# A change to a kernel

A Trainium2 kernel in Tile. Each change is traced through the code before it is run; then its result is given, and at the end why.

## The inputs

From the reference program:

~~~python
D_MODEL = 1024
BATCH = 1
SEQ = 256
DEPTH = 2
HEAD_DIM = 64
N_ATTN_HEADS = 8
N_KV_GROUPS = 2
GQA_RATIO = N_ATTN_HEADS // N_KV_GROUPS
ATTN_WIDTH = N_ATTN_HEADS * HEAD_DIM
N_MLP_GROUPS = 8
MLP_WIDTH = N_MLP_GROUPS * HEAD_DIM
MIX_WIDTH = ATTN_WIDTH + MLP_WIDTH
KV_WIDTH = N_KV_GROUPS * HEAD_DIM
N_BRANCH = 3
GATE_WIDTH = N_ATTN_HEADS * N_BRANCH
IN_SIZES = [ATTN_WIDTH] + [KV_WIDTH] * 6 + [GATE_WIDTH, MLP_WIDTH, MLP_WIDTH]
IN_WIDTH = ATTN_WIDTH + 6 * KV_WIDTH + GATE_WIDTH + 2 * MLP_WIDTH
ROT_DIM = HEAD_DIM // 4
ROPE_THETA = 500000.0
CMP_LEN = 32
CMP_STRIDE = 16
CMP_HIDDEN = 256
SEL_LEN = 64
N_SELECT = 16
WINDOW = 512
Q_BLOCK = 128
CHUNK = 128
D_FF = 2816
CONV_WIDTH = 3
PLE_DIM = 256
NORM_EPS = 1e-6
NEG = -1e30
FORCED = 1e9
kernel_name = "hybrid_nsa_gmlp_convffn_trunk"
_drawn_inputs = setup_inputs
def setup_inputs(seed: int = 0) -> dict:
    key = jax.random.key(seed)
    ks = jax.random.split(key, 32)
    L = DEPTH
    def nrm(k, shape, scale):
        return jax.random.normal(k, shape, dtype=jnp.float32) * scale
    def gain(k, shape):
        return 1.0 + nrm(k, shape, 0.05)
    return {
        "x": nrm(ks[0], (BATCH, SEQ, D_MODEL), 1.0),
        "p": nrm(ks[1], (DEPTH, BATCH, SEQ, PLE_DIM), 1.0),
        "pre_mix_g": gain(ks[2], (L, D_MODEL)),
        "w_in": nrm(ks[3], (L, D_MODEL, IN_WIDTH), D_MODEL ** -0.5),
        "cmp_pe": nrm(ks[4], (L, 2, CMP_LEN, HEAD_DIM), 0.1),
        "cmp_w1": nrm(ks[5], (L, 2, CMP_LEN * HEAD_DIM, CMP_HIDDEN), (CMP_LEN * HEAD_DIM) ** -0.5),
        "cmp_b1": nrm(ks[6], (L, 2, CMP_HIDDEN), 0.02),
        "cmp_w2": nrm(ks[7], (L, 2, CMP_HIDDEN, HEAD_DIM), CMP_HIDDEN ** -0.5),
        "cmp_b2": nrm(ks[8], (L, 2, HEAD_DIM), 0.02),
        "gmlp_ln_g": gain(ks[9], (L, MLP_WIDTH)),
        "gmlp_ln_b": nrm(ks[10], (L, MLP_WIDTH), 0.02),
        "gmlp_ws": nrm(ks[11], (L, N_MLP_GROUPS, CHUNK, CHUNK), 0.5 * CHUNK ** -0.5),
        "gmlp_bs": 1.0 + nrm(ks[12], (L, N_MLP_GROUPS, CHUNK), 0.1),
        "attn_out_g": gain(ks[13], (L, ATTN_WIDTH)),
        "mlp_out_g": gain(ks[14], (L, MLP_WIDTH)),
        "w_o": nrm(ks[15], (L, MIX_WIDTH, D_MODEL), MIX_WIDTH ** -0.5),
        "post_mix_g": gain(ks[16], (L, D_MODEL)),
        "pre_ffn_g": gain(ks[17], (L, D_MODEL)),
        "w_up": nrm(ks[18], (L, D_MODEL, 2 * D_FF), D_MODEL ** -0.5),
        "conv_w": nrm(ks[19], (L, CONV_WIDTH, 2 * D_FF), CONV_WIDTH ** -0.5),
        "conv_b": nrm(ks[20], (L, 2 * D_FF), 0.02),
        "w_down": nrm(ks[21], (L, D_FF, D_MODEL), D_FF ** -0.5),
        "post_ffn_g": gain(ks[22], (L, D_MODEL)),
        "ple_norm_g": gain(ks[23], (L, D_MODEL)),
        "w_ple_gate": nrm(ks[24], (L, D_MODEL, D_MODEL), D_MODEL ** -0.5),
        "w_ple_proj": nrm(ks[25], (L, PLE_DIM, D_MODEL), PLE_DIM ** -0.5),
    }
def setup_inputs(seed=0):
    import zlib
    import numpy as np
    out = dict(_drawn_inputs(seed))
    spreads = {}
    factors = {'cmp_b1': 3.416, 'gmlp_ln_g': 5.071, 'gmlp_ln_b': 23.874, 'ple_norm_g': 7.337}
    for name, (base, spread) in spreads.items():
        noise = np.random.default_rng([zlib.crc32(name.encode()), seed]).standard_normal(out[name].shape)
        drawn = base * np.exp(spread * noise) if base else spread * noise
        out[name] = __import__('jax').numpy.asarray(drawn.astype(out[name].dtype))
    for name, factor in factors.items():
        out[name] = (out[name] * factor).astype(out[name].dtype)
    return out
~~~

## The kernel

This version passes the check below. Parts that the changes do not touch are left out, as marked.

~~~python
from contextlib import ExitStack
import numpy as np
import concourse.bass as bass
import concourse.tile as tile
from concourse import mybir
from concourse._compat import with_exitstack
F32 = mybir.dt.float32
F32R = mybir.dt.float32r
BF = mybir.dt.bfloat16
AF = mybir.ActivationFunctionType
ALU = mybir.AluOpType
P = 128
L = 2
S = 256
D = 1024
# ... lines 16 to 21 left out
C_KV = list(range(512, 768)) + list(range(768, 896)) + list(range(1024, 1152))
C_Q = QCOLS
C_V = list(range(896, 1024)) + list(range(1152, 1280)) + [1280 + c for c in GCOLS]
C_U = list(range(1304, 1816))
C_G = list(range(1816, 2328))
PAR = {}
_o = 0
for _n, _w in (("bs", 8), ("pe", 32), ("b1", 4), ("conv_w", 132), ("conv_b", 44), ("w2", 256), ("b2", 128)):
    PAR[_n] = (_o, _w)
    _o += _w
# ... lines 32 to 34 left out
for _n, _w in (("pre_mix", 1024), ("ln_g", 512), ("ln_b", 512), ("mlp_out", 512), ("attn_out", 512),
               ("post_mix", 1024), ("pre_ffn", 1024), ("post_ffn", 1024), ("ple", 1024)):
    ROW[_n] = (_o, _w)
    _o += _w
NROW = _o
CST = {}
_o = 0
for _n, _w in (("cos", 32), ("sin", 32), ("ccos", 16), ("csin", 16), ("mask", 256), ("cmask", 32),
               ("cones", 32), ("blk", 8), ("fold", 128), ("ident", 128)):
    CST[_n] = (_o, _w)
# ... lines 45 to 54 stand in the diff
TAIL = 3
FFN = []
_d = 0
for _f in range(NF):
    FFN.append(("up", _f))
    if _f >= LAG and (_f - LAG) % 2 == 1 and _d < 11 - TAIL:
        FFN.append(("down", _d))
        _d += 1
FFN += [("down", i) for i in range(_d, 11)]
CHUNKS += [(k, 2048) for k in FFN]
CHUNKS += [(("gate", n, i), 2048) for n in range(2) for i in range(2)]
NCH = len(CHUNKS)
CIDX = {c[0]: i for i, c in enumerate(CHUNKS)}
COFF = []
_o = 0
for _l in range(L):
    for _k, _w in CHUNKS:
        COFF.append(_o)
        _o += P * _w
WTOT = _o
# ... lines 75 to 80 stand in the diff
    E = ctx.enter_context
    keep = E(tc.tile_pool(name="keep", bufs=1))
    rawp = E(tc.tile_pool(name="rawp", bufs=RAW_BUFS))
    hlp = E(tc.tile_pool(name="hlp", bufs=HL_BUFS))
    parp = E(tc.tile_pool(name="parp", bufs=2))
    mp = E(tc.tile_pool(name="mp", bufs=M_BUFS))
    x1p = E(tc.tile_pool(name="x1p", bufs=1))
    sm = E(tc.tile_pool(name="sm", bufs=16))
    psp = E(tc.tile_pool(name="psp", bufs=8, space=bass.MemoryType.PSUM))
    E(tc.manual_schedule())
    cnt = [0]
    def nm(s):
        cnt[0] += 1
        return f"{s}_{cnt[0]}"
    def m(cols=512, dt=F32):
        return mp.tile([P, cols], dt, tag="m", name=nm("m"))
    def ps():
        return psp.tile([P, 512], F32, tag="ps", name=nm("ps"))
    def small(c=1):
        return sm.tile([P, c], F32, tag=f"s{c}", name=nm("s"), bufs=16 if c < 8 else 6 if c < 48 else 2)
    raws, hls = {}, {}
    st = {"dma": 0, "split": 0, "part": 0, "old": 0, "tick": 0}
# ... lines 103 to 105 left out
    def emit_dma(parts=1):
# ... lines 107 to 109 left out
        w = CHUNKS[i % NCH][1]
        r = rawp.tile([P, 2048], F32, tag="raw", name=nm("raw"))
# ... lines 112 to 117 left out
    def split_high(parts=2):
        i = st["split"]
        w = CHUNKS[i % NCH][1]
        if st["part"] == 0:
            hls[i] = hlp.tile([P, 2, 2048], F32R, tag="hl", name=nm("hl"))
        j = st["part"]
        a, b = j * w // parts, (j + 1) * w // parts
        nc.scalar.activation(hls[i][:, 0, a:b], raws[i][:, a:b], AF.Copy)
        pend.append((i, a, b, j == parts - 1))
# ... lines 127 to 139 left out
    def tick(every=2):
        st["tick"] += 1
        if st["tick"] % every == 0:
            if pend:
                split_low()
            if can_split():
                split_high()
    def wget(l, key):
        i = l * NCH + CIDX[key]
        while st["split"] <= i:
            assert can_split(), (key, st)
            split_high()
        while pend and pend[0][0] <= i:
            split_low()
        return hls[i]
    def wdone(l, *keys):
        for key in keys:
            finished.add(l * NCH + CIDX[key])
        while st["old"] in finished:
            hls.pop(st["old"])
            st["old"] += 1
# ... lines 161 to 168 left out
    def load_row(l, name):
        o, w = ROW[name]
        g = [m() for _ in range(w // 512)]
        for i, v in enumerate(g):
            nc.sync.dma_start(v, rows[l, o + i * 512:o + (i + 1) * 512].partition_broadcast(P))
        return g
# ... lines 175 to 177 left out
    for _ in range(RAW_BUFS - 1):
        emit_dma()
    pt = load_par(0)
    def C(n):
        o, w = CST[n]
        return cs[:, o:o + w]
    ident = C("ident")
    nhalf = keep.tile([P, 1], F32, name="nhalf")
    nc.vector.memset(nhalf, -0.5)
    X0 = keep.tile([P, 2, 8, S], F32R, name="X0")
    kT = keep.tile([P, 2, 2, 528], F32R, name="kT")
    def load_ws(l):
        ws = [m(), m()]
        for i in range(2):
            nc.sync.dma_start(ws[i], wsT[l, :, i * 512:(i + 1) * 512])
            v = ws[i].rearrange("p (g t) -> p g t", g=4)
            nc.gpsimd.affine_select(v, v, pattern=[[0, 4], [1, P]], compare_op=ALU.is_ge, fill=0.0,
                                    base=0, channel_multiplier=-1)
        return ws
# ... lines 197 to 206 left out
        nc.gpsimd.tensor_tensor(r, v, nhalf, op=ALU.pow)
        return r
    def xpose(src, X, k0, t):
        b = ps()
        for c in range(4):
            nc.tensor.transpose(b[:, c * P:(c + 1) * P], src[:, c * P:(c + 1) * P], ident)
        bv = b.rearrange("p (k t) -> p k t", k=4)
        hi = X[:, 0, k0:k0 + 4, t * P:(t + 1) * P]
        nc.scalar.activation(hi, bv, AF.Copy)
        nc.vector.tensor_tensor(X[:, 1, k0:k0 + 4, t * P:(t + 1) * P], bv, hi.bitcast(F32), op=ALU.subtract)
    def mm3(o, X, k, t, w, start, stop):
        xh = X[:, 0, k, t * P:(t + 1) * P]
        xl = X[:, 1, k, t * P:(t + 1) * P]
        nc.tensor.matmul(o, xh, w[0], start=start, stop=False)
        nc.tensor.matmul(o, xh, w[1], start=False, stop=False)
        nc.tensor.matmul(o, xl, w[0], start=False, stop=stop)
    def norm_stat(t):
        ss = small(2)
# ... lines 225 to 227 left out
    def gained(t, g):
        y = [m(), m()]
        for n in range(2):
            nc.vector.tensor_tensor(y[n], h[:, t, n * 512:(n + 1) * 512], g[n], op=ALU.mult)
        return y
    def xpose2(y, X, t):
        for n in range(2):
            xpose(y[n], X, 4 * n, t)
    def post_update(t, banks, gb):
        ss = small(2)
        tmp = [m(), m()]
        for n in range(2):
            square_mean(banks[n], ss[:, n:n + 1])
            nc.vector.tensor_tensor(tmp[n], banks[n], gb[n], op=ALU.mult)
        r = rstd_of(ss, 2)
        for n in range(2):
            hv = h[:, t, n * 512:(n + 1) * 512]
            nc.vector.scalar_tensor_tensor(hv, tmp[n], r, hv, op0=ALU.mult, op1=ALU.add)
    def rope(v, n, cos, sin, p=P):
        ab = m()[:p, :n * 32].rearrange("p (s n d) -> p s n d", s=2, n=n)
        a, b = ab[:, 0], ab[:, 1]
        nc.vector.tensor_tensor(a, v[:, :, 0:16], cos.unsqueeze(1).to_broadcast([p, n, 16]), op=ALU.mult)
        nc.vector.tensor_tensor(b[:, :, 0:8], v[:, :, 8:16], sin[:, 0:8].unsqueeze(1).to_broadcast([p, n, 8]),
                                op=ALU.mult)
        nc.vector.tensor_tensor(b[:, :, 8:16], v[:, :, 0:8], sin[:, 8:16].unsqueeze(1).to_broadcast([p, n, 8]),
                                op=ALU.mult)
        nc.vector.tensor_tensor(v[:, :, 0:16], a, b, op=ALU.add)
    def trans(o, ap):
        k = ap.shape[0]
        nc.tensor.transpose(o, ap, ident[:k, :k])
    def G(n):
        o, w = PAR[n]
        return pt[:, o:o + w]
    xpose2(gained(0, g_in), X0, 0)
    rs = [norm_stat(0), None]
    y_in = gained(1, g_in)
    rs[1] = norm_stat(1)
# ... lines 265 to 285 stand in the diff
            v = d4(z)
            nc.scalar.activation(v[:, :, 0, :], o.rearrange("p (n d) -> p n d", n=8), AF.Copy, scale=rs[t])
            rope(v[:, n0:, 0, :], 8 - n0, C("cos")[:, t * 16:(t + 1) * 16], C("sin")[:, t * 16:(t + 1) * 16])
            nc.vector.tensor_copy(v[:, :, 1, :], v[:, :, 0, :])
        def k_trans(t, z):
            b = ps()
            for c in range(4):
                trans(b[:, c * P:(c + 1) * P], z[:, c * P:(c + 1) * P])
            b2 = ps()
            for gi in range(2):
                for i, br in enumerate((0, 1) if t == 0 else (1, 0)):
                    c = 4 + br * 2 + gi
                    trans(b2[:, (gi * 2 + i) * P:(gi * 2 + i + 1) * P], z[:, c * P:(c + 1) * P])
            bv = b.rearrange("p (c t) -> p c t", c=4)
            nc.scalar.activation(F[0:64, :, t * P:(t + 1) * P], bv[0:64], AF.Copy)
            if t == 0:
# ... lines 302 to 308 stand in the diff
            nc.vector.tensor_tensor(kT[:, 1, :, o0:o0 + 256], b2v, hi.bitcast(F32), op=ALU.subtract)
        q2 = [None, None]
        def q_trans(t, z):
            q2[t] = [m(512, F32R), m(512, F32R)]
            bs = [ps(), ps()]
            for i in range(8):
                trans(bs[i // 4][:, (i % 4) * P:(i % 4 + 1) * P], z[:, i * P:(i + 1) * P])
            for half in range(2):
# ... lines 317 to 338 stand in the diff
            v = m()
            nc.scalar.activation(v, o, AF.Gelu_apprx_tanh, scale=rs[t])
            return v
        def gmlp_ln(t, v):
            bst = small(6)
            nc.vector.bn_stats(bst, v)
            mv = small(2)
            nc.vector.bn_aggr(mv, bst)
            ve = small()
            nc.vector.tensor_scalar(ve, mv[:, 1:2], EPS, None, op0=ALU.add)
            r = small()
            nc.gpsimd.tensor_tensor(r, ve, nhalf, op=ALU.pow)
            nc.vector.tensor_scalar(v, v, mv[:, 0:1], r, op0=ALU.subtract, op1=ALU.mult)
            nc.vector.tensor_tensor(v, v, ln[0], op=ALU.mult)
            for i in range(2):
                nc.vector.tensor_tensor(
                    vn[i].rearrange("p (g c d) -> p g c d", g=4, c=2)[:, :, t, :],
                    v[:, i * 256:(i + 1) * 256].rearrange("p (g d) -> p g d", g=4),
                    ln[1][:, i * 256:(i + 1) * 256].rearrange("p (g d) -> p g d", g=4), op=ALU.add)
        def gmlp_u(t, o):
            ug[t] = m()
            nc.scalar.activation(ug[t], o, AF.Gelu_apprx_tanh, scale=rs[t])
        Xc = [None, None]
        def cmp_x(kv):
            xf = m()
            pe = G("pe")[:, kv * 16:(kv + 1) * 16]
            Xc[kv] = [m(512, F32R), m(512, F32R)]
            xv = xf.rearrange("p (e g n) -> p e g n", e=16, g=2)
            nc.gpsimd.memset(xv[:, :, :, 15:16], 0.0)
            for half in range(2):
                src = F[:, 2 * kv:2 * kv + 2, 16 * half:16 * half + 240].rearrange(
                    "p g (n e two) -> p e g n two", e=8, two=2)[:, :, :, :, 0]
                pv = pe[:, half * 8:(half + 1) * 8].unsqueeze(2).unsqueeze(3).to_broadcast([P, 8, 2, 15])
                nc.vector.tensor_tensor(xv[:, half * 8:(half + 1) * 8, :, 0:15], src, pv, op=ALU.add)
            for half in range(2):
                v = Xc[kv][half].rearrange("p (e s c) -> p e s c", e=8, s=2)
# ... lines 375 to 395 stand in the diff
            hh = m()
            for c in range(2):
                nc.tensor.matmul(o[:, c * P:c * P + n], y[0:64, c * P:(c + 1) * P], C("fold")[0:64, 0:n],
                                 start=True, stop=True)
            for c in range(2):
# ... lines 401 to 520 stand in the diff
                nc.scalar.activation(p[:, i * n:(i + 1) * n], sx[:, i * n:(i + 1) * n], AF.Exp, scale=-1.0,
                                     bias=mn[:, i:i + 1], accum_out=at["sums"][:, i * 8 + hp:i * 8 + hp + 1])
            at["p", hp] = p
        def att_T(t, hp):
            at = A[t]
            p = at.pop(("p", hp))
            nb = 2 if t == 0 else 4
            b = ps()
# ... lines 529 to 535 stand in the diff
            at["pt", hp] = pT_
        def att_V(t, hp):
            at = A[t]
            gi = hp % 2
            if hp % 4 == 0:
                at["ob"] = ps()
            ob = at["ob"]
            pT_ = at.pop(("pt", hp))
            for br in range(2):
                o = ob[:, br * 256 + (hp % 4) * 64:br * 256 + (hp % 4) * 64 + 64]
                c0 = br * 128 + gi * 64
                if t == 0:
                    nc.tensor.matmul(o, pT_[:, br * P:(br + 1) * P], zv[0][:, c0:c0 + 64], start=True, stop=True)
                else:
                    for i, kt in enumerate((1, 0)):
                        nc.tensor.matmul(o, pT_[:, (br * 2 + i) * P:(br * 2 + i + 1) * P], zv[kt][:, c0:c0 + 64],
                                         start=(i == 0), stop=(i == 1))
        def att_O(t, q0):
            at = A[t]
            ob = at["ob"]
            cf = small(8)
            cv = cf.rearrange("p (b n) -> p b n", b=2)
            sums = at["sums"].rearrange("p (b n) -> p b n", b=2)[:, :, q0:q0 + 4]
            nc.vector.reciprocal(cv, sums)
            gt = gate_of(t).rearrange("p (b n) -> p b n", b=3)[:, 1:3, q0:q0 + 4]
            nc.vector.tensor_tensor(cv, cv, gt, op=ALU.mult)
            tmp = m()
# ... lines 563 to 568 stand in the diff
            mx = small(8)
            nc.vector.tensor_reduce(mx, s3, axis=mybir.AxisListType.X, op=ALU.max)
            nc.vector.tensor_tensor(s3, s3, mx.unsqueeze(2).to_broadcast([P, 8, 16]), op=ALU.subtract)
            nc.scalar.activation(at["sc"][:, 0:128], at["sc"][:, 0:128], AF.Exp, scale=0.125)
            on = C("cones")[:, t * 16:(t + 1) * 16].unsqueeze(1).to_broadcast([P, 8, 16])
            nc.vector.tensor_tensor(s3, s3, on, op=ALU.mult)
            s8 = small(8)
            nc.vector.tensor_reduce(s8, s3, axis=mybir.AxisListType.X, op=ALU.add)
            nc.vector.tensor_scalar(s8, s8, 1e-30, None, op0=ALU.max)
            c8 = small(8)
            nc.vector.reciprocal(c8, s8)
            nc.vector.tensor_tensor(c8, c8, gate_of(t)[:, 0:8], op=ALU.mult)
            nc.vector.tensor_tensor(s3, s3, c8.unsqueeze(2).to_broadcast([P, 8, 16]), op=ALU.mult)
        def att_cmpT(t):
            at = A[t]
            b = ps()
            nc.tensor.transpose(b[:, 0:P], at["sc"][:, 0:128], ident)
            at["pc"] = m()
            nc.vector.tensor_copy(at["pc"][:, 0:P], b[:, 0:P])
# ... lines 588 to 594 stand in the diff
            half_stat(at["ao"], g_attn[0])
        def att_x(t):
            xpose(A.pop(t)["ao"], X1, 0, t)
        mixo = {}
        def wo_unit(t, k, n):
            if t not in mixo:
                mixo[t] = [ps(), ps()]
# ... lines 602 to 650 stand in the diff
            for n in range(2):
                for k in range(4):
                    wo_unit(t, k, n)
                    if t == 1 and n == 1 and k % 2 == 1:
                        wdone(l, ("wo", k // 2))
                    if ticks:
                        tick()
                    if (n, k) in hooks:
                        hooks[n, k]()
        def mix_update(t):
            post_update(t, mixo[t], gpost)
            r = norm_stat(t)
            y = [m(), m()]
            for n in range(2):
                nc.vector.scalar_tensor_tensor(y[n], h[:, t, n * 512:(n + 1) * 512], r, gffn[n],
                                               op0=ALU.mult, op1=ALU.mult)
            return y
        pf = m()
        nc.sync.dma_start(pf, pT[l])
        ph = m(512, F32R)
# ... lines 671 to 677 stand in the diff
                if k % 2 == 1 and n == 1:
                    wdone(l, ("wo", k // 2))
                tick()
                if (k, n) == (5, 1):
                    att_x(1)
        ya = mix_update(0)
        wo_attn(1)
        yb = mix_update(1)
        pp = {}
        W = wget(l, ("proj",))
        for t in range(2):
            if t == 1:
                xpose2(ya, X0, 0)
            for n in range(2):
                o = ps()
                for k in range(2):
                    xh = ph[:, k * 256 + t * P:k * 256 + (t + 1) * P]
                    xl = pl[:, k * 256 + t * P:k * 256 + (t + 1) * P]
                    c0 = k * 1024 + n * 512
                    hi, lo = W[:, 0, c0:c0 + 512], W[:, 1, c0:c0 + 512]
# ... lines 698 to 701 left out
                nc.scalar.activation(pp[t, n], o, AF.Copy, scale=0.5)
        wdone(l, ("proj",))
        xpose2(yb, X0, 1)
        gT = {}
        cw = G("conv_w")
        cb = G("conv_b")
        def up(f):
            W = wget(l, ("up", f))
            o = ps()
            for s in range(2):
                ov = o[:, s * 256:(s + 1) * 256]
                for k in range(8):
                    c0 = k * 256 + s * 128
                    hi, lo = W[:, 0, c0:c0 + 128], W[:, 1, c0:c0 + 128]
                    nc.tensor.matmul(ov, hi, X0[:, 0, k, :], start=(k == 0), stop=False)
                    nc.tensor.matmul(ov, hi, X0[:, 1, k, :], start=False, stop=False)
                    nc.tensor.matmul(ov, lo, X0[:, 0, k, :], start=False, stop=(k == 7))
                    if k % 2 == 1:
                        tick()
            wdone(l, ("up", f))
            c = m()
            for s in range(2):
                ci = s * NF + f
                nc.scalar.activation(c[:, s * 256:(s + 1) * 256], o[:, s * 256:(s + 1) * 256], AF.Identity,
                                     bias=cb[:, ci:ci + 1], scale=cw[:, 88 + ci:88 + ci + 1])
            for s in range(2):
                ci = s * NF + f
                cv = c[:, s * 256:(s + 1) * 256]
                ov = o[:, s * 256:(s + 1) * 256]
# ... lines 731 to 743 left out
        def down_unit(f, t, n):
            W = wget(l, ("down", f // 2))
            xh = gT[f][:, t * P:(t + 1) * P]
            xl = gT[f][:, 256 + t * P:256 + (t + 1) * P]
            c0 = (f % 2) * 1024 + n * 512
# ... lines 749 to 785 left out
        def gate(t, n, hooks={}):
            o = ps()
            for c in range(2):
                W = wget(l, ("gate", n, c))
# ... lines 790 to 808 left out
        gate(0, 1, hooks={3: lambda: xpose2(yp, X1, 1)})
        if l + 1 < L:
            y0 = gained(0, g_in)
            rs = [norm_stat(0), None]
        gate(1, 0)
        gate(1, 1, hooks={1: lambda: xpose2(y0, X0, 0)} if l + 1 < L else {})
        if l + 1 < L:
            y_in = gained(1, g_in)
# ... lines 817 to 823 left out
def _constants():
    c = np.zeros((P, NCST), np.float32)
    def put(n, a):
        o, w = CST[n]
        c[:a.shape[0], o:o + w] = a
# ... lines 829 to 832 left out
    ccos, csin = _rope_tables(n * 16 + 31)
# ... lines 834 to 872 left out
def _layout(inputs):
# ... lines 874 to 876 left out
        for i, (key, w) in enumerate(CHUNKS):
# ... lines 878 to 880 left out
    def put(l, n, v):
        o, w = PAR[n]
        par[l, :, o:o + w] = v
# ... lines 884 to 898 left out
def kernel(**inputs):
# ... lines 900 to 903 left out
    for name, a in _layout(inputs).items():
        arrays[f"in_{name}_dram"] = a
        args.append(nc.dram_tensor(f"in_{name}_dram", a.shape, mybir.dt.from_np(a.dtype), kind="ExternalInput").ap())
    args.append(nc.dram_tensor("out_0_dram", (S, D), F32, kind="ExternalOutput").ap())
# ... lines 908 to 911 left out
~~~

## The check

Each version is built for the chip and then run in the instruction-level simulator with its race detector on. The run must end, and the outputs must be finite and agree with the reference within bounds. A version can fail by a data race, a semaphore race, a deadlock, NaN or inf, wrong values, a read of memory that it has not written, or a refusal by the build. The simulator fills memory that was never written with NaN and refuses most reads of bytes that still belong to an earlier tile. Tile gives a tile its slot at its first write; tiles of one tag take their slots in the order in which the code first writes them, while other ready work may be reordered; a deadlock over slots is found when the kernel is built.

## Change 1, to the kernel above

~~~diff
--- before.py
+++ after.py
@@ -45,10 +45,11 @@
     _o += _w
 NCST = _o
 CHUNKS = []
-for _n in ("KV", "Q", "G"):
+for _n, _w in (("KV", 2048), ("Q", 2048), ("V", 1120)):
+    CHUNKS += [((_n, 0), _w), ((_n, 1), _w)]
+CHUNKS += [(("w1", kv, i), 2048) for kv in range(2) for i in range(2)]
+for _n in ("G", "U"):
     CHUNKS += [((_n, 0), 2048), ((_n, 1), 2048)]
-CHUNKS += [(("w1", kv, i), 2048) for kv in range(2) for i in range(2)]
-CHUNKS += [(("U", 0), 2048), (("U", 1), 2048), (("V", 0), 1120), (("V", 1), 1120)]
 CHUNKS += [(("wo", i), 2048) for i in (2, 3, 0, 1)]
 CHUNKS += [(("proj",), 2048)]
 LAG = 7
@@ -75,6 +76,10 @@
 HL_BUFS = 4
 RAW_BUFS = 3
 M_BUFS = 29
+QX = (3, 3)
+EL, TL, VL = 1, 2, 3
+EV = 4
+FL = ([1.6] * 12, [1.2] * 12)
 @with_exitstack
 def tile_trunk(ctx: ExitStack, tc: tile.TileContext, x, pT, wst, par, rows, wsT, cst, out):
     nc = tc.nc
@@ -265,21 +270,39 @@
     for l in range(L):
         early = x1p.tile([P, 4, 1024], F32, tag="x1", name=nm("early"))
         F = early[:, 0].rearrange("p (c t) -> p c t", c=4)
-        def win(key, t, w=512, ticks=True, hooks={}):
-            o = ps()
-            for c in range(2):
-                W = wget(l, (key, c))
-                for kk in range(4):
-                    k = c * 4 + kk
-                    mm3(o[:, :w], X0, k, t, (W[:, 0, kk * w:(kk + 1) * w], W[:, 1, kk * w:(kk + 1) * w]),
-                        k == 0, k == 7)
-                    if kk == 3 and t == 1:
-                        wdone(l, (key, c))
-                    if ticks:
-                        tick()
-                    if k in hooks:
-                        hooks[k]()
-            return o
+        def win(key, t, done, w=512, hooks={}):
+            box = []
+            def unit(k):
+                if k == 0:
+                    box.append(ps())
+                W = wget(l, (key, k // 4))
+                c0 = (k % 4) * w
+                mm3(box[0][:, :w], X0, k, t, (W[:, 0, c0:c0 + w], W[:, 1, c0:c0 + w]), k == 0, k == 7)
+                if k % 4 == 3 and t == 1:
+                    wdone(l, (key, k // 4))
+                if k == 7:
+                    done(box.pop())
+                if k in hooks:
+                    hooks[k]()
+            return [(w / 800.0, lambda k=k: unit(k)) for k in range(8)]
+        todo = []
+        due = [0.0, 0.0]
+        def run(units):
+            for c, u in units:
+                u()
+                due[1] += c
+                while due[1] >= 0.64:
+                    due[1] -= 0.64
+                    tick()
+        def fill(c):
+            due[0] += c
+            while todo and due[0] > 0:
+                due[0] -= todo[0][0]
+                run([todo.pop(0)])
+            due[0] = min(due[0], 0.0)
+        def drain():
+            fill(1e6)
+            due[0] = 0.0
         def d4(z):
             return z.rearrange("p (n s d) -> p n s d", n=8, s=2)
         def heads_evac(z, t, o, n0):
@@ -302,7 +325,7 @@
                 nc.scalar.activation(F[64:128, :, 0:127], bv[64:128, :, 1:128], AF.Copy)
             else:
                 nc.scalar.activation(F[64:128, :, 127:255], bv[64:128], AF.Copy)
-            o0 = 272 if t == 0 else 0
+            o0 = 256 if t == 0 else 0
             b2v = b2.rearrange("p (g c) -> p g c", g=2)
             hi = kT[:, 0, :, o0:o0 + 256]
             nc.scalar.activation(hi, b2v, AF.Copy)
@@ -317,22 +340,16 @@
                 qv = q2[t][half]
                 nc.scalar.activation(qv, bs[half], AF.Copy)
                 nc.vector.tensor_tensor(qv[64:128], bs[half][64:128], qv[64:128].bitcast(F32), op=ALU.subtract)
-        o = win("KV", 0)
-        zkv0 = early[:, 1]
-        heads_evac(zkv0, 0, o, 4)
-        o = win("Q", 0, hooks={3: lambda: xpose2(y_in, X0, 1)})
+        zkv = [early[:, 1], early[:, 2]]
+        zq = early[:, 3]
+        run(win("KV", 0, lambda o: heads_evac(zkv[0], 0, o, 4)))
+        run(win("Q", 0, lambda o: heads_evac(zq, 0, o, 0), hooks={QX[l]: lambda: xpose2(y_in, X0, 1)}))
         ln = load_row(l, "ln_g") + load_row(l, "ln_b")
-        k_trans(0, zkv0)
-        zq0 = early[:, 3]
-        heads_evac(zq0, 0, o, 0)
-        o = win("KV", 1)
-        q_trans(0, zq0)
-        zkv1 = early[:, 2]
-        heads_evac(zkv1, 1, o, 4)
-        o = win("Q", 1)
-        k_trans(1, zkv1)
-        zq1 = early[:, 3]
-        heads_evac(zq1, 1, o, 0)
+        k_trans(0, zkv[0])
+        run(win("KV", 1, lambda o: heads_evac(zkv[1], 1, o, 4)))
+        q_trans(0, zq)
+        run(win("Q", 1, lambda o: heads_evac(zq, 1, o, 0)))
+        k_trans(1, zkv[1])
         vn = [m(), m()]
         ug = [None, None]
         def gmlp_v(t, o):
@@ -375,21 +392,26 @@
                 sv = xf[:, half * 256:(half + 1) * 256].rearrange("p (e c) -> p e c", e=8)
                 nc.scalar.activation(v[:, :, 0, :], sv, AF.Copy)
                 nc.vector.tensor_tensor(v[:, :, 1, :], sv, v[:, :, 0, :].bitcast(F32), op=ALU.subtract)
+        yc = [None, None]
         def cmp_w1(kv):
-            o = ps()
-            for i in range(16):
-                W = wget(l, ("w1", kv, i // 8))
-                xs = Xc[kv][i // 8][:, (i % 8) * 64:(i % 8) * 64 + 64]
-                for s in range(2):
-                    nc.tensor.matmul(o[0:64, 0:256], xs, W[:, s, (i % 8) * 256:(i % 8) * 256 + 256],
-                                     start=(i == 0 and s == 0), stop=(i == 15 and s == 1))
-                if i % 8 == 7:
-                    wdone(l, ("w1", kv, i // 8))
-                if i % 2 == 1:
-                    tick()
-            y = m()
-            nc.scalar.activation(y[0:64, 0:256], o[0:64, 0:256], AF.Copy)
-            return y
+            box = []
+            def unit(j):
+                if j == 0:
+                    box.append(ps())
+                o = box[0]
+                for i in range(4 * j, 4 * j + 4):
+                    W = wget(l, ("w1", kv, i // 8))
+                    xs = Xc[kv][i // 8][:, (i % 8) * 64:(i % 8) * 64 + 64]
+                    for s in range(2):
+                        nc.tensor.matmul(o[0:64, 0:256], xs, W[:, s, (i % 8) * 256:(i % 8) * 256 + 256],
+                                         start=(i == 0 and s == 0), stop=(i == 15 and s == 1))
+                if j % 2 == 1:
+                    wdone(l, ("w1", kv, j // 2))
+                if j == 3:
+                    yc[kv] = m()
+                    nc.scalar.activation(yc[kv][0:64, 0:256], o[0:64, 0:256], AF.Copy)
+                    box.pop()
+            return [(0.86, lambda j=j: unit(j)) for j in range(4)]
         def cmp_hid(kv, y):
             o = ps()
             n = 32 if kv == 0 else 128
@@ -401,120 +423,51 @@
                 nc.scalar.activation(hh[:, c * P:c * P + n], o[:, c * P:c * P + n], AF.Gelu_apprx_tanh,
                                      bias=G("b1")[:, kv * 2 + c:kv * 2 + c + 1])
             return hh
-        cmp_x(0)
-        cmp_x(1)
-        o = win("G", 0)
-        q_trans(1, zq1)
-        v0 = gmlp_v(0, o)
-        y0 = cmp_w1(0)
-        o = win("G", 1)
-        v1 = gmlp_v(1, o)
-        hid0 = cmp_hid(0, y0)
-        ws = load_ws(l)
-        y1 = cmp_w1(1)
-        kc = m()
-        oc = ps()
-        for c in range(2):
-            nc.tensor.matmul(oc[0:32, 0:64], hid0[:, c * P:c * P + 32], G("w2")[:, c * 64:(c + 1) * 64],
-                             start=(c == 0), stop=(c == 1))
-        nc.vector.tensor_tensor(kc[0:32, 0:64], oc[0:32, 0:64], G("b2")[0:32, 0:64], op=ALU.add)
-        rope(kc[0:32, 0:64].rearrange("p (n d) -> p n d", n=1), 1, C("ccos")[0:32], C("csin")[0:32], p=32)
-        nc.vector.tensor_copy(kc[0:32, 64:128], kc[0:32, 0:64])
-        o = win("U", 0)
-        gmlp_u(0, o)
-        gmlp_ln(0, v0)
-        hid1 = cmp_hid(1, y1)
-        oc = ps()
-        trans(oc[:, 0:32], kc[0:32, 0:128])
-        ocv = oc[:, 0:32].rearrange("p (g n) -> p g n", g=2)
-        nc.scalar.activation(kT[:, 0, :, 256:272], ocv, AF.Copy)
-        nc.vector.tensor_tensor(kT[:, 1, :, 256:272], ocv, kT[:, 0, :, 256:272].bitcast(F32), op=ALU.subtract)
-        o = win("U", 1)
-        gmlp_u(1, o)
-        gmlp_ln(1, v1)
-        warm = small()
-        nc.scalar.activation(warm, nhalf, AF.Exp)
-        oc = ps()
-        for c in range(2):
-            nc.tensor.matmul(oc[:, 0:64], hid1[:, c * P:(c + 1) * P], G("w2")[:, 128 + c * 64:128 + (c + 1) * 64],
-                             start=(c == 0), stop=(c == 1))
-        vc = m()
-        nc.vector.tensor_tensor(vc[:, 0:64], oc[:, 0:64], G("b2")[:, 64:128], op=ALU.add)
-        vbd = m()
-        nc.vector.tensor_tensor(vbd.rearrange("p (b d) -> p b d", b=8),
-                                vc[:, 0:64].unsqueeze(1).to_broadcast([P, 8, 64]),
-                                C("blk").unsqueeze(2).to_broadcast([P, 8, 64]), op=ALU.mult)
         zv = [None, None]
         gates = small(48)
+        def gate_of(t):
+            return gates[:, t * 24:(t + 1) * 24]
         def v_evac(t, o):
             zv[t] = m()
             nc.scalar.activation(zv[t][:, 0:280], o[:, 0:280], AF.Copy, scale=rs[t])
-        o = win("V", 0, 280, ticks=False)
-        v_evac(0, o)
+            nc.scalar.activation(gate_of(t), zv[t][:, 256:280], AF.Tanh, scale=0.5)
+            nc.vector.tensor_scalar(gate_of(t), gate_of(t), 0.5, 0.5, op0=ALU.mult, op1=ALU.add)
         def half_stat(src, g):
             ss = small(2)
             square_mean(src, ss[:, 0:1])
             r = rstd_of(ss, 1)
             nc.vector.scalar_tensor_tensor(src, src, r, g, op0=ALU.mult, op1=ALU.mult)
-        mlp = [m(), m()]
-        g_mlp = load_row(l, "mlp_out")
-        g_attn = load_row(l, "attn_out")
-        for i in range(2):
-            o = ps()
-            for gg in range(4):
-                nc.tensor.matmul(o[:, gg * P:(gg + 1) * P], ws[i][:, gg * P:(gg + 1) * P],
-                                 vn[i][:, gg * P:(gg + 1) * P], start=True, stop=True)
-            ov = o.rearrange("p (g c d) -> p g c d", g=4, c=2)
-            bs = G("bs")[:, i * 4:(i + 1) * 4].unsqueeze(2).to_broadcast([P, 4, 64])
-            for t in range(2):
-                dst = mlp[t][:, i * 256:(i + 1) * 256].rearrange("p (g d) -> p g d", g=4)
-                nc.vector.tensor_tensor(dst, ov[:, :, t, :], bs, op=ALU.add)
-                nc.vector.tensor_tensor(dst, dst, ug[t][:, i * 256:(i + 1) * 256].rearrange("p (g d) -> p g d", g=4),
-                                        op=ALU.mult)
-        for t in range(2):
-            half_stat(mlp[t], g_mlp[0])
-        o = win("V", 1, 280, ticks=False)
-        v_evac(1, o)
-        for t in range(2):
-            nc.scalar.activation(gates[:, t * 24:(t + 1) * 24], zv[t][:, 256:280], AF.Tanh, scale=0.5)
-        nc.vector.tensor_scalar(gates, gates, 0.5, 0.5, op0=ALU.mult, op1=ALU.add)
-        def gate_of(t):
-            return gates[:, t * 24:(t + 1) * 24]
         A = {}
         def att_S(t, hp):
             gi = hp % 2
             if hp == 0:
-                A[t] = dict(sums=small(16), sc=m(), ao=m())
+                A[t] = dict(sums=small(16), ao=m())
             at = A[t]
             qq = q2[t][hp // 4][:, (hp % 4) * P:(hp % 4 + 1) * P]
-            kk = [kT[:, i, gi] for i in range(2)]
-            b0 = ps()
+            b = ps()
             sx = m()
             mn = small(2)
+            c0 = 256 if t == 0 else 0
+            for i in range(2):
+                nc.tensor.matmul(b[:, c0:512], qq, kT[:, i, gi, c0:512], start=(i == 0), stop=(i == 1))
             if t == 0:
-                for i in range(2):
-                    nc.tensor.matmul(b0[:, 0:272], qq, kk[i][:, 256:528], start=(i == 0), stop=(i == 1))
-                cof, srcs = 0, [b0[:, 16:144], b0[:, 144:272]]
+                srcs = [b[:, 256:384], b[:, 384:512]]
                 dst = [sx[:, 0:128], sx[:, 128:256]]
                 msk = C("mask")[:, 0:128]
             else:
-                b1 = ps()
-                for i in range(2):
-                    nc.tensor.matmul(b0[:, 0:272], qq, kk[i][:, 128:400], start=(i == 0), stop=(i == 1))
-                for i in range(2):
-                    rhs = bass.AP(tensor=kk[i].tensor, offset=kk[i].offset, ap=[list(kk[i].ap[0]), [400, 2], [1, 128]])
-                    nc.tensor.matmul(b1[:, 0:256].rearrange("p (b c) -> p b c", b=2), qq, rhs,
-                                     start=(i == 0), stop=(i == 1))
-                cof = 128
-                srcs = [b0[:, 0:288].rearrange("p (b c) -> p b c", b=2)[:, :, 0:128],
-                        b1[:, 0:256].rearrange("p (b c) -> p b c", b=2)]
+                win1 = b[:, 0:128]
+                srcs = [b[:, 128:384].rearrange("p (b c) -> p b c", b=2),
+                        bass.AP(tensor=win1.tensor, offset=win1.offset,
+                                ap=[list(win1.ap[0]), [384, 2], [1, 128]])]
                 dst = [sx[:, i * 256:(i + 1) * 256].rearrange("p (b c) -> p b c", b=2) for i in range(2)]
                 msk = C("mask").rearrange("p (b c) -> p b c", b=2)
             for i in range(2):
                 nc.vector.tensor_tensor_reduce(dst[i], srcs[i], msk, -0.125, 3e38, ALU.add, ALU.min,
                                                mn[:, i:i + 1])
-            nc.vector.tensor_tensor(at["sc"][:, hp * 16:(hp + 1) * 16], b0[:, cof:cof + 16],
-                                    C("cmask")[:, t * 16:(t + 1) * 16], op=ALU.add)
+            at["s", hp] = sx, mn
+        def att_E(t, hp):
+            at = A[t]
+            sx, mn = at.pop(("s", hp))
             n = 128 if t == 0 else 256
             p = m()
             for i in range(2):
@@ -529,7 +482,7 @@
             for i in range(nb):
                 nc.tensor.transpose(b[:, i * P:(i + 1) * P], p[:, i * P:(i + 1) * P], ident)
             pT_ = m()
-            if hp % 2:
+            if t == 0 or hp % 4 < EV:
                 nc.scalar.activation(pT_[:, 0:nb * P], b[:, 0:nb * P], AF.Copy)
             else:
                 nc.vector.tensor_copy(pT_[:, 0:nb * P], b[:, 0:nb * P])
@@ -563,6 +516,19 @@
             nc.vector.tensor_tensor(tmp.rearrange("p (n d) -> p n d", n=8), ob.rearrange("p (n d) -> p n d", n=8),
                                     cf.unsqueeze(2).to_broadcast([P, 8, 64]), op=ALU.mult)
             nc.vector.tensor_tensor(at["ao"][:, q0 * 64:q0 * 64 + 256], tmp[:, 0:256], tmp[:, 256:512], op=ALU.add)
+        def att_C(t):
+            at = A[t]
+            b = ps()
+            for hp in range(8):
+                qq = q2[t][hp // 4][:, (hp % 4) * P:(hp % 4 + 1) * P]
+                for i in range(2):
+                    nc.tensor.matmul(b[:, hp * 16:(hp + 1) * 16], qq, kT[:, i, hp % 2, 512:528],
+                                     start=(i == 0), stop=(i == 1))
+            at["sc"] = m()
+            nc.vector.tensor_tensor(at["sc"][:, 0:128].rearrange("p (h n) -> p h n", h=8),
+                                    b[:, 0:128].rearrange("p (h n) -> p h n", h=8),
+                                    C("cmask")[:, t * 16:(t + 1) * 16].unsqueeze(1).to_broadcast([P, 8, 16]),
+                                    op=ALU.add)
         def att_cmp(t):
             at = A[t]
             s3 = at["sc"][:, 0:128].rearrange("p (h n) -> p h n", h=8)
@@ -588,7 +554,7 @@
         def att_cmpV(t):
             at = A[t]
             at["oc"] = ps()
-            nc.tensor.matmul(at["oc"], at["pc"][:, 0:P], vbd, start=True, stop=True)
+            nc.tensor.matmul(at["oc"], at["pc"][:, 0:P], vbd[0], start=True, stop=True)
         def att_end(t):
             at = A[t]
             nc.vector.tensor_tensor(at["ao"], at["ao"], at["oc"], op=ALU.add)
@@ -602,49 +568,111 @@
             W = wget(l, ("wo", k // 2))
             c0 = (k % 2) * 1024 + n * 512
             mm3(mixo[t][n], X1, k, t, (W[:, 0, c0:c0 + 512], W[:, 1, c0:c0 + 512]), k == 4, k == 3)
-        fillers = [lambda k=k, n=n: wo_unit(0, k, n) for k in range(4, 8) for n in range(2)]
-        def fill(n=1):
-            for _ in range(n):
-                if fillers:
-                    fillers.pop(0)()
-                    tick()
-        seq = [(t, hp) for t in range(2) for hp in range(8)]
-        NS = len(seq)
-        TL, VL = 2, 4
-        for i in range(NS + VL):
-            if i < NS:
-                att_S(*seq[i])
-            if i == 3:
-                X1 = x1p.tile([P, 2, 8, S], F32R, tag="x1", name=nm("X1"))
-                for t in range(2):
-                    xpose(mlp[t], X1, 4, t)
-            if i == 16:
-                att_cmp(1)
-            if i >= 9:
-                fill()
-            if 0 <= i - VL < NS:
-                t, hp = seq[i - VL]
-                att_V(t, hp)
-                if hp % 4 == 3:
-                    att_O(t, hp - 3)
-            if 0 <= i - TL < NS:
-                att_T(*seq[i - TL])
-            if i == 10:
-                att_cmp(0)
-            for t, i0 in ((0, 12), (1, 17)):
-                if i == i0:
-                    att_cmpT(t)
-                if i == i0 + 1:
-                    att_cmpV(t)
-            if i == 14:
-                att_end(0)
-            if i == 17:
-                att_x(0)
-            if i < 9:
-                tick(1)
+        def steps(t, hooks, early_s=0):
+            for i in range(8 + VL):
+                if i < 8 and i >= early_s:
+                    att_S(t, i)
+                if 0 <= i - EL < 8:
+                    att_E(t, i - EL)
+                if i in hooks:
+                    hooks[i]()
+                fill(FL[t][i])
+                if 0 <= i - VL < 8:
+                    att_V(t, i - VL)
+                    if (i - VL) % 4 == 3:
+                        att_O(t, i - VL - 3)
+                if 0 <= i - TL < 8:
+                    att_T(t, i - TL)
+        kc = [None]
+        def cmp_k(hid):
+            kc[0] = m()
+            v = kc[0]
+            oc = ps()
+            for c in range(2):
+                nc.tensor.matmul(oc[0:32, 0:64], hid[:, c * P:c * P + 32], G("w2")[:, c * 64:(c + 1) * 64],
+                                 start=(c == 0), stop=(c == 1))
+            nc.vector.tensor_tensor(v[0:32, 0:64], oc[0:32, 0:64], G("b2")[0:32, 0:64], op=ALU.add)
+            rope(v[0:32, 0:64].rearrange("p (n d) -> p n d", n=1), 1, C("ccos")[0:32], C("csin")[0:32], p=32)
+            nc.vector.tensor_copy(v[0:32, 64:128], v[0:32, 0:64])
+        def cmp_kT():
+            oc = ps()
+            trans(oc[:, 0:32], kc[0][0:32, 0:128])
+            ocv = oc[:, 0:32].rearrange("p (g n) -> p g n", g=2)
+            nc.scalar.activation(kT[:, 0, :, 512:528], ocv, AF.Copy)
+            nc.vector.tensor_tensor(kT[:, 1, :, 512:528], ocv, kT[:, 0, :, 512:528].bitcast(F32), op=ALU.subtract)
+        vbd = [None]
+        def cmp_v(hid):
+            oc = ps()
+            for c in range(2):
+                nc.tensor.matmul(oc[:, 0:64], hid[:, c * P:(c + 1) * P], G("w2")[:, 128 + c * 64:128 + (c + 1) * 64],
+                                 start=(c == 0), stop=(c == 1))
+            vc = m()
+            nc.vector.tensor_tensor(vc[:, 0:64], oc[:, 0:64], G("b2")[:, 64:128], op=ALU.add)
+            vbd[0] = m()
+            nc.vector.tensor_tensor(vbd[0].rearrange("p (b d) -> p b d", b=8),
+                                    vc[:, 0:64].unsqueeze(1).to_broadcast([P, 8, 64]),
+                                    C("blk").unsqueeze(2).to_broadcast([P, 8, 64]), op=ALU.mult)
+        cmp_x(0)
+        gv = [None, None]
+        hid = [None, None]
+        def put(d, i, v):
+            d[i] = v
+        todo += win("V", 0, lambda o: v_evac(0, o), 280)
+        todo += win("V", 1, lambda o: v_evac(1, o), 280)
+        todo += cmp_w1(0) + cmp_w1(1)
+        todo += win("G", 0, lambda o: put(gv, 0, gmlp_v(0, o)))
+        steps(0, {1: lambda: q_trans(1, zq), 3: lambda: cmp_x(1)})
+        drain()
+        ws = load_ws(l)
+        g_mlp = load_row(l, "mlp_out")
+        g_attn = load_row(l, "attn_out")
+        run(win("G", 1, lambda o: put(gv, 1, gmlp_v(1, o)),
+                hooks={0: lambda: put(hid, 0, cmp_hid(0, yc[0])), 2: lambda: put(hid, 1, cmp_hid(1, yc[1])),
+                       3: lambda: gmlp_ln(0, gv[0]), 5: lambda: cmp_k(hid[0])}))
+        run(win("U", 0, lambda o: gmlp_u(0, o),
+                hooks={1: lambda: cmp_v(hid[1]), 2: lambda: cmp_kT(), 4: lambda: gmlp_ln(1, gv[1])}))
+        run(win("U", 1, lambda o: gmlp_u(1, o), hooks={3: lambda: att_S(1, 0), 5: lambda: att_S(1, 1)}))
+        def mixing(i):
+            o = ps()
+            for gg in range(4):
+                nc.tensor.matmul(o[:, gg * P:(gg + 1) * P], ws[i][:, gg * P:(gg + 1) * P],
+                                 vn[i][:, gg * P:(gg + 1) * P], start=True, stop=True)
+            ov = o.rearrange("p (g c d) -> p g c d", g=4, c=2)
+            bs = G("bs")[:, i * 4:(i + 1) * 4].unsqueeze(2).to_broadcast([P, 4, 64])
+            for t in range(2):
+                dst = mlp[t][:, i * 256:(i + 1) * 256].rearrange("p (g d) -> p g d", g=4)
+                nc.vector.tensor_tensor(dst, ov[:, :, t, :], bs, op=ALU.add)
+                nc.vector.tensor_tensor(dst, dst, ug[t][:, i * 256:(i + 1) * 256].rearrange("p (g d) -> p g d", g=4),
+                                        op=ALU.mult)
+        mlp = [m(), m()]
+        mixing(0)
+        mixing(1)
+        for t in range(2):
+            half_stat(mlp[t], g_mlp[0])
+        X1 = x1p.tile([P, 2, 8, S], F32R, tag="x1", name=nm("X1"))
+        def b0():
+            att_C(0)
+            att_cmp(0)
+        def b1():
+            for t in range(2):
+                xpose(mlp[t], X1, 4, t)
+        def b2():
+            att_cmpT(0)
+            att_C(1)
+        def b3():
+            att_cmpV(0)
+            att_end(0)
+        def b4():
+            att_cmp(1)
+        def b6():
+            att_x(0)
+            att_cmpT(1)
+        todo += [(0.64, lambda k=k, n=n: wo_unit(0, k, n)) for k in range(4, 8) for n in range(2)]
+        n_mlp = len(todo)
+        todo += [(0.64, lambda k=k, n=n: wo_unit(0, k, n)) for n in range(2) for k in range(4)]
+        steps(1, {0: b0, 1: b1, 2: b2, 3: b3, 4: b4, 6: b6, 8: lambda: att_cmpV(1)}, early_s=2)
         att_end(1)
-        fill(99)
-        fill(99)
+        drain()
         gpost = load_row(l, "post_mix")
         gffn = load_row(l, "pre_ffn")
         def wo_attn(t, ticks=True, hooks={}):
@@ -671,7 +699,6 @@
         pl = m(512, F32R)
         nc.scalar.activation(ph, pf, AF.Copy)
         nc.vector.tensor_tensor(pl, pf, ph.bitcast(F32), op=ALU.subtract)
-        wo_attn(0)
         for k in range(4, 8):
             for n in range(2):
                 wo_unit(1, k, n)
~~~

### Trace

1. Hunks in order.
   - CHUNKS order becomes KV, Q, V, w1, G, U, then wo (2,3,0,1), proj.
   - New constants: QX, EL/TL/VL = 1/2/3, EV, FL.
   - `win` returns eight costed units; `run`, `fill`, `drain` and `todo` are added.
   - kT layout: the t=0 keys move from column 272 to 256.
   - KV/Q scheduling: one `zq` replaces zq0 and zq1.
   - `cmp_w1` becomes four units, and the compressed-branch code moves into functions.
   - `att_S` uses one bank; `att_E` and `att_C` are new; PSUM evacuation choice in `att_T` changes.
   - `steps` replaces the attention loop, with hooks b0 to b6, X1 (tag "x1", bufs=1), and wo units placed in `todo`.
   - `wo_attn(0)` is removed.

2. Chunk order against use. KV uses indices 0,1; Q 2,3; V 4,5; w1 6 to 9; G 10,11; U 12,13; wo 14 to 17. V 0 and V 1 are queued first, then `cmp_w1(0) + cmp_w1(1)`, then G 0. G 1, U 0 and U 1 run after `drain()`. First uses are ascending. At most four chunks are live: KV and Q together at the start, and wo 2,3,0,1 near the end, against HL_BUFS = 4. `wdone` fires at k%4==3 when t==1, after the last matmul of that chunk. The body of `can_split` is left out; nothing printed conflicts with it.

3. Does the single `zq` lose data? Q 0 is evacuated into early[:,3], `q_trans(0, zq)` reads it, and only afterwards does Q 1's `done` write it. `q_trans(1, zq)` comes at hook 1 of steps(0). Tile orders the overwrite behind those reads. Closed.

4. kT columns. For t=1 the branch order is (1,0) at 0:256, so 0:128 is br1 and 128:256 is br0. For t=0 the order is (0,1) at 256:512, so 256:384 is br0 and 384:512 is br1. `att_S(0)` takes 256:384 and 384:512, as needed. `att_S(1)` takes b[:,128:384] as br0 (t1, t0). The hand-built pattern `[384, 2], [1, 128]` reads 0:128 and 384:512, br1 (t1, t0). Both match the mask order and V's `(1, 0)`. The 512 fp32 columns fill one 2 KiB bank exactly. The pattern ends at element 511, inside the row.

5. Does `att_C` read the compressed keys before they exist? It reads kT 512:528. `cmp_kT` writes them at hook 2 of U 0, after `cmp_k(hid[0])` at hook 5 of G 1. `att_C(0)` is in b0 of steps(1), later. Its eight groups use disjoint 16-column ranges and each finishes before the next starts. The Trainium skill's page "PSUM — Partial Sum Buffer" says `first_mm` clears bits and not data, so completed ranges survive.

6. Early attention. `att_S(0, 0)` reads kT 256:512 from `k_trans(0)` and q2[0] from `q_trans(0)`, both before steps(0). V 0 at cost 280/800 = 0.35 gives 2.8 in total. The first `fill(1.6)` runs five units; the second brings the total to 3.2 and completes V 0 at i=1. `att_V(0, 0)` at i=3 needs zv[0], already written. V 1 ends at total 5.6; w1(0) starts at i=3, and `cmp_x(0)` was traced before steps. w1(1) starts after 5.6 + 3.44 = 9.04, past hook 3 where `cmp_x(1)` writes Xc[1]. `att_O` of the first half falls at i=6 and reads gates, filled by then.

7. Slots of tag m. In U 1 the visible long-lived tiles are q2 (4), zv (2), one written ao, vn (2), ws (2), gains (2), vbd, ug (2) and two sx: 18. A few temporaries keep this below 29. PSUM in steps(1): mixo 2, ob 1, oc 1, plus transients, within 8. No slot cycle is visible.

8. Mixing and X1. `X1 = x1p.tile(...)` only creates the name; its first bytes come from b1: `xpose(mlp[t], X1, 4, t)`. Before steps(1), `todo` receives eight units for k=4..7, then eight for k=0..3. Are these held back until X1 is written? `drain()` left `due[0] = 0.0`. In steps(1) at i=0, `att_S` is skipped since early_s=2, and hook 0 is b0, which has only `att_C(0)` and `att_cmp(0)`. Then comes the unconditional `fill(FL[t][i])`, which is `fill(1.2)`.

9. Run `fill(1.2)` by hand: due[0]=1.2, pop (0.64), `wo_unit(0,4,0)` is issued, due 0.56; pop, `wo_unit(0,4,1)`, due -0.08. Each calls `mm3(mixo[t][n], X1, k, t, ...)`, reading `X[:, 0, 4, 0:128]` and `X[:, 1, 4, 0:128]`. b1 is hook 1, one iteration later. So six matmuls read X1 at k=4 before any write to X1 exists in the program. Tile can order a read after an earlier write, but no earlier write exists to order against. The single x1 slot was last `early`, a different tile.

10. Could a guard delay it? `n_mlp = len(todo)` is assigned and used nowhere in the printed lines; `fill` tests only `todo and due[0] > 0`. Nothing closes it.

11. The same flaw recurs for k=0..3. The first eight units cost 5.12. Cumulative fill is 4.8 at i=3 and 6.0 at i=4, so `wo_unit(0,0,0)` is issued at i=4. `att_x(0)`, which writes X1 rows 0..3 for t=0, is b6 at i=6. That is a second read of unwritten columns.

12. Remaining places. The accumulation order for t=0 is k=4..7 then 0..3 per n, so `start` at k==4 and `stop` at k==3 hold, and the queued k=0..3 units replace `wo_attn(0)`.

13. Weighing: the layouts, chunk order and compressed branch hold. The reads of X1 at i=0 precede its first write in program order on every schedule, in layer 0 already. The forecast is a refused or NaN-filled read of memory not written for this tile, with a builder refusal a lesser possibility.

Verdict before the run: it reads memory that it has not written, or goes out of bounds (chance of passing: 4 in 100).

### Result

The version read memory that it had not written, or went out of bounds.

~~~text
RuntimeError: Attempt to read data for sbuf tensor X1_205_999 (id: 164) accessed memory that's potentially conflicting with
  - early_23_145 (line 271, id: 31)
~~~

## Trying a fix

Steps 8 and 9 found it: tensor `X1_205_999` (id 164) is read by `wo_unit(0, 4, 0)` before `b1` writes it, while its bytes still belong to `early_23_145` (line 271, id 31). Step 11 is the same slip for k=0 to 3. Queue each group after its writer.

~~~diff
--- before.py
+++ after.py
@@ -657,4 +657,5 @@
             for t in range(2):
                 xpose(mlp[t], X1, 4, t)
+            todo.extend([(0.64, lambda k=k, n=n: wo_unit(0, k, n)) for k in range(4, 8) for n in range(2)])
         def b2():
             att_cmpT(0)
@@ -668,7 +669,5 @@
             att_x(0)
             att_cmpT(1)
-        todo += [(0.64, lambda k=k, n=n: wo_unit(0, k, n)) for k in range(4, 8) for n in range(2)]
-        n_mlp = len(todo)
-        todo += [(0.64, lambda k=k, n=n: wo_unit(0, k, n)) for n in range(2) for k in range(4)]
+            todo.extend([(0.64, lambda k=k, n=n: wo_unit(0, k, n)) for n in range(2) for k in range(4)])
         steps(1, {0: b0, 1: b1, 2: b2, 3: b3, 4: b4, 6: b6, 8: lambda: att_cmpV(1)}, early_s=2)
         att_end(1)
~~~

With `todo` empty at i=0, `fill` issues nothing and leaves no credit. The k=4 to 7 units follow `b1`, and the k=0 to 3 units follow `att_x(0)` at i=6; the first group is finished by i=4. Accumulation order, tag m order and chunk order stay, with four wo chunks in four slots. The moved ticks and a hidden value fault are the remaining risks, judged small. Chance of passing: 86 in 100.

The patched version passed the check.

The pass bears out both moves together; no run tested either `extend` alone, and nothing was run on a chip. This is a cure: each wo group now enters `todo` after its writer, and both remain interleaved with attention. Given up is the filler work of i=0 and of i=5, where `fill` now finds `todo` empty. The unused `n_mlp` went too. No printed line shows a further place to mend.

## Why change 1 failed

The deciding rule comes from the stated check: a tile gets its slot at its first write, and most reads of bytes that still belong to an earlier tile are refused, this one included. The older passing kernel was protected by `X1` being filled at i == 3, by `if i >= 9:` before `fill()`, and by `wo_attn(0)` coming after `att_x(0)`.

A chip would be harmed too: by the code, the products use whatever bytes lie there and are never redone. That was not run.

The trace in hindsight. Step 9 decided it, with step 8 setting up the order, and both hold. The result settles the doubt of step 13 between a refusal at read time and one by the builder: the kernel was built and the read was refused. Step 11's arithmetic recounts correctly, but the first run stopped before reaching that read, and the patched version removes it together with the first. Step 2 leaned on the left-out `can_split`, and step 7's slot count is partial because some tiles of tag m are made in left-out lines; the pass shows no trouble from either in the patched version.

To carry over. When work moves into a cost-driven queue, run the budget by hand from the first trip and check that each queued unit's operands are written by code that comes before their read at the earliest `fill` able to pop it, separately for each part of the tile filled at a different time.
